# A change to a kernel

A Trainium2 kernel in raw Bass. Each change is traced through the code before it is run; then its result is given, and at the end why.

## The inputs

From the reference program:

~~~python
D_MODEL = 1024
BATCH = 1
SEQ = 256
DEPTH = 2
N_A_LAYERS = DEPTH // 2
N_B_LAYERS = DEPTH - N_A_LAYERS
POOL_WINDOWS = (2, 4, 8, 16)
N_POOL_GROUPS = len(POOL_WINDOWS)
POOL_GROUP = D_MODEL // N_POOL_GROUPS
HEAD_DIM = 128
N_HEADS = D_MODEL // HEAD_DIM
MOBA_BLOCK = 256
MOBA_TOPK = 3
Q_CHUNK = 64
D_FF = ((8 * D_MODEL // 3 + 255) // 256) * 256
ROPE_THETA = 10000.0
EPS = 1e-6
N_SUBLAYERS = 3
N_MOD = 3 * N_SUBLAYERS
MACARON_WEIGHT = 0.5
DEPTH_2 = 1
CHUNK = 64
Q_BLOCK = 128
SSM_WIDTH = 1024
SSM_GROUP = 16
SSM_GROUPS = SSM_WIDTH // SSM_GROUP
SSM_STATE = 64
DT_MIN = 1e-3
DT_MAX = 1e-1
MLA_HEADS = 16
QK_NOPE = 64
QK_ROPE = 32
V_HEAD = 64
Q_LORA = 256
KV_LORA = 256
MLA_WIDTH = MLA_HEADS * V_HEAD
ROPE_BASE = 10000.0
IN_SPLITS = (SSM_WIDTH, SSM_WIDTH, Q_LORA, KV_LORA, QK_ROPE, MLA_WIDTH, D_MODEL, D_MODEL)
IN_WIDTH = sum(IN_SPLITS)
_drawn_inputs = setup_inputs
def setup_inputs(seed=0):
    out = dict(first_inputs(seed))
    for name, value in second_inputs(seed + 1).items():
        if name != "x":
            out[name + "_2"] = value
    return out
def setup_inputs(seed=0):
    import zlib
    import numpy as np
    out = dict(_drawn_inputs(seed))
    spreads = {}
    factors = {'kv_norm': 5.585,
     'k_norm': 8.0,
     'q_norm': 8.0,
     'b_ada_2': 5.838,
     'g_pre_2': 8.0,
     'ssm_log_dt_2': 31.88,
     'ssm_a_re_2': 64.0,
     'ssm_a_im_2': 24.328,
     'ssm_b_re_2': 36.48,
     'ssm_b_im_2': 36.208,
     'ssm_c_re_2': 35.024,
     'ssm_c_im_2': 37.456,
     'b_glu_2': 64.0,
     'g_q_norm_2': 8.0,
     'g_kv_norm_2': 8.0,
     'g_post_2': 64.0}
    for name, (base, spread) in spreads.items():
        noise = np.random.default_rng([zlib.crc32(name.encode()), seed]).standard_normal(out[name].shape)
        drawn = base * np.exp(spread * noise) if base else spread * noise
        out[name] = __import__('jax').numpy.asarray(drawn.astype(out[name].dtype))
    for name, factor in factors.items():
        out[name] = (out[name] * factor).astype(out[name].dtype)
    return out
~~~

## The kernel

This version passes the check below. Parts that the changes do not touch are left out, as marked.

~~~python
from contextlib import ExitStack
import numpy as np
import concourse.bass as bass
from concourse import mybir
F32 = mybir.dt.float32
F32R = mybir.dt.float32r
I32 = mybir.dt.int32
ALU = mybir.AluOpType
ACT = mybir.ActivationFunctionType
AX = mybir.AxisListType.X
P = 128
D = 1024
KT = D // P
T = 256
FFN_TILES = 22
# ... lines 16 to 24 left out
UNIT, N_UNITS = {}, 0
for _name, _n in PHASES:
    UNIT[_name] = N_UNITS
# ... lines 28 to 36 left out
M_LAYER = [0, 88]
M_KV, M_2 = 72, 160
N_MOD = 184
# ... lines 40 to 46 stand in the diff
    OWNER += {"x": ["d", "a"], "y": ["a", "d"]}.get(_who, [_who] * 2) * (_n // 2) + [_who] * (_n % 2)
TILE_UNITS = {"pool": None, "qup": ("qup", 0, 2), "kvup": ("kvup", 0, 3)}
FINISHED, _parts = {}, 0
# ... lines 50 to 80 left out
NCH = T // STEP
CH = 8
LAGS = STEP + 1
OUT_AT = [1, 3, 6, 8, 11]
V_AT = {2: (0, 1, 2, 3), 5: (4, 5), 10: (6, 7)}
# ... lines 86 to 92 stand in the diff
    return TILE["att2+zm"] + 2 * g
LATE = (1, 2, 3)
LATE_STAGE = {1: 2, 2: 3, 3: 6}
def head_unit(f, n):
    return (UNIT["head2"] if f == 2 else FFN_BASE[f]) + n
def g_unit(f, j):
    return (head_unit(f, 0) if j < 2 else FFN_BASE[f]) + (2 * j if j < 2 else 3 * j - (2 if f in LATE else 1))
# ... lines 100 to 105 left out
def rows_before(stage):
    return KT * sum(n not in LATE_STAGE.values() for n in range(stage))
def build_program(nc, stream, gstream, c_rows_d, k_tab_d, vecs_d, cons_d, mask2_d, band_d, xin, pos_d, ssm_bw, ssm_bn, ssm_c, out):
    with ExitStack() as ctx:
        def sb(name, shape, dt=F32):
            return ctx.enter_context(nc.sbuf_tensor(name, shape, dt))
        def sem(name):
            return ctx.enter_context(nc.semaphore(name))
# ... lines 114 to 123 left out
        a_hi, a_lo = as_hi[:, :, 0:T], as_lo[:, :, 0:T]
# ... lines 125 to 133 left out
        coef = sb("coef", [P, 9, 32])
        mods = sb("mods", [P, N_MOD])
        eps_root = sb("eps_root", [P, 1])[:]
        att_s = sb("att_s", [P, 2, 16])
# ... lines 138 to 140 left out
        arena = sb("arena", [P, 23936])
# ... lines 142 to 146 left out
        def region(kb, shape):
            return region_at(kb * 256, shape)
        rx = region(36, [T])
# ... lines 150 to 158 left out
        t_buf = region(56, [KT, T])
# ... lines 160 to 193 left out
            return gel_pairs[:, f // 2, 0, (f % 2) * T:(f % 2 + 1) * T]
        def gel_at(f):
            return gel_pairs[:, f // 2, 1, (f % 2) * T:(f % 2 + 1) * T]
# ... lines 197 to 209 stand in the diff
            return nc.dram_tensor(name, shape, F32, kind="Internal").ap()
        a_dram = scratch("a_dram", (32, 2 * P))
        w_dram = scratch("w_dram", (STEP - 1, KT, P, P))
# ... lines 213 to 218 stand in the diff
        used = sem("used")
        g_quarter = [[sem(f"g_quarter{i}{q}") for q in range(4)] for i in range(2)]
        g_done = sem("g_done")
# ... lines 222 to 226 left out
        c_in, mask_in, out_st = sem("c_in"), sem("mask_in"), sem("out_st")
        a_turned, a_copied, a_stored, a_in = sem("a_turned"), sem("a_copied"), sem("a_stored"), sem("a_in")
        bw_in, w_made, w_stored, ba_in = sem("bw_in"), sem("w_made"), sem("w_stored"), sem("ba_in")
        ca_done, bn_in, k_done, k_copied = sem("ca_done"), sem("bn_in"), sem("k_done"), sem("k_copied")
        k_made, k_stored, tt_clear, tt_in = sem("k_made"), sem("k_stored"), sem("tt_clear"), sem("tt_in")
        u_stored, u_in, gel_stored, gel_in = sem("u_stored"), sem("u_in"), sem("gel_stored"), sem("gel_in")
# ... lines 233 to 239 stand in the diff
        shift_cols, sq_pair, scaled_done, late_hh = sem("shift_cols"), sem("sq_pair"), sem("scaled_done"), sem("late_hh")
        shifts_out = sem("shifts_out")
# ... lines 242 to 254 left out
        af_done, ah_done, al_done = sem("af_done"), sem("ah_done"), sem("al_done")
# ... lines 256 to 259 left out
        bu_done, bu_free, zz_done = sem("bu_done"), sem("bu_free"), sem("zz_done")
        y_done, gel_done, gv_done = sem("y_done"), sem("gel_done"), sem("gv_done")
        zm_done, glm_done = sem("zm_done"), sem("glm_done")
        zero_cols = sem("zero_cols")
        fin_done = sem("fin_done")
        done_sem = {"used": used, "part": part_done}
        def wait_tile(eng, o):
            which, n = FINISHED[o]
            eng.wait_ge(done_sem[which], n)
        def wait_freed(eng, o):
            who, n = freed_count(o)
            eng.wait_ge(freed[who], n)
        def vec(name, a=0, n=1):
            return vecs[:, VEC[name] + a:VEC[name] + a + n]
        def con(name, n):
            return cons[:, CON[name]:CON[name] + n]
        ident, ones = con("ident", P), con("ones", P)
        cos1, sin1 = con("cos1", T), con("sin1", T)
        STAGE = [(M_LAYER[0], 8 + M_LAYER[0], ("norm_g", 0)), (24, 32, ("norm_g", 8)), (48, 56, ("norm_g", 16)),
                 (88, 96, ("norm_g", 24)), (M_KV, M_KV + 8, ("kv_norm", 0)), (112, 120, ("norm_g", 32)),
                 (136, 144, ("norm_g", 40)), (M_2, M_2 + 8, ("g_pre", 0))]
        N_STAGES = len(STAGE)
# ... lines 282 to 285 left out
        def load_unit(sp, u, slot, i=0):
# ... lines 287 to 289 left out
        def split_hi(act, u, i=0):
            act.wait_ge(landed[u % LAND], i * (16 * 12 // LAND) + 16 * (u // LAND + 1))
            if u >= RING:
                act.wait_ge(used, i * 12 + (u - RING + 1))
            nc.scalar.copy(w_hi[:, u % RING], land[:, u % LAND]).then_inc(hi_done, 1)
        def split_lo(dve, u, i=0):
            dve.wait_ge(hi_done, i * 12 + (u + 1))
            nc.vector.tensor_tensor(w_lo[:, u % RING], land[:, u % LAND], w_hi[:, u % RING].bitcast(F32),
                                    ALU.subtract).then_inc(lo_done, 1)
        def products(pe, outs, pairs, start=True, stop=True, **kw):
            last = None
            for n, (lh, ll, rh, rl) in enumerate(pairs):
                first, end = start and n == 0, stop and n == len(pairs) - 1
                nc.tensor.matmul(outs, lh, rh, start=first, stop=False, **kw)
                nc.tensor.matmul(outs, lh, rl, start=False, stop=False, **kw)
                last = nc.tensor.matmul(outs, ll, rh, start=False, stop=end, **kw)
            return last
        def w_tile(u, a, n):
            return w_hi[:, u % RING, a:a + n], w_lo[:, u % RING, a:a + n]
        block = ctx.enter_context(nc.Block())
        @block.sync
        def _(sp):
# ... lines 312 to 318 left out
            def units(name, n):
# ... lines 320 to 397 left out
            sp.dma_start(con("mask", 3 * P), mask2_d).then_inc(mask_in, 16)
            units("lat", 4)
            units("kr", 1)
# ... lines 401 to 404 left out
            units("u", 6)
            units("qup", 4)
# ... lines 407 to 412 stand in the diff
            sp.wait_ge(tt_clear, 1)
            k_rows = k_dram.rearrange("f (j g p) m -> g p (f j) m", j=4, g=2)
# ... lines 415 to 439 left out
            for k in range(4):
# ... lines 441 to 443 left out
                sp.wait_ge(gel_done, 2 * k + 2)
# ... lines 445 to 450 left out
                load_unit(sp, u, u % LAND)
                u += 1
# ... lines 453 to 466 stand in the diff
                for k in range(KT):
                    pe.wait_ge(sq_done, KT * n + k + 1)
                    m = nc.tensor.matmul(nrm[:, 0:T], ones, t_buf[:, k], start=(k == 0), stop=(k == KT - 1))
                m.then_inc(nrm_done, 1)
            def keep_busy(n, rows=cos1, n_out=7):
                for _ in range(n):
                    nc.tensor.matmul(yT[n_out], ones, rows, start=True, stop=True)
            def column_unit(u, o, hi, lo, split_sem=None, before=0, n_out=P):
                wait_bank(pe, o)
                pe.wait_ge(lo_done, u + 1)
                for k in range(KT):
                    if split_sem is not None:
                        pe.wait_ge(split_sem, before + k + 1)
                    pair = (*w_tile(u, k * n_out, n_out), hi[:, k], lo[:, k])
                    m = products(pe, tiles[0:n_out, o % 2, 0:T], [pair], start=(k == 0), stop=(k == KT - 1))
                m.then_inc(used, 1)
            def first_units(u, outs, hi, lo, before, fresh=(0, 1, 2), paired=True, between=None):
# ... lines 484 to 488 left out
                pe.wait_ge(lo_done, u + (2 if paired else 1))
# ... lines 490 to 493 left out
                for c in range(2 if paired else 1, 3):
                    pe.wait_ge(lo_done, u + c + 1)
# ... lines 496 to 510 left out
            def late_columns(u, o, hi, lo, sem_, before, late=1):
                early = KT - late
                for c in range(2):
                    wait_bank(pe, o + c)
                    pe.wait_ge(lo_done, u + c + 1)
                    for k in range(early):
                        if c == 0:
                            pe.wait_ge(sem_, before + k + 1)
                        products(pe, tiles[:, (o + c) % 2, 0:T], [(*w_tile(u + c, k * P, P), hi[:, k], lo[:, k])],
                                 start=(k == 0), stop=False)
                for c in range(2):
                    for k in range(early, KT):
                        if c == 0:
                            pe.wait_ge(sem_, before + k + 1)
                        m = products(pe, tiles[:, (o + c) % 2, 0:T],
                                     [(*w_tile(u + c, k * P, P), hi[:, k], lo[:, k])], start=False, stop=(k == KT - 1))
                    m.then_inc(used, 1)
# ... lines 528 to 692 left out
            for part, bank_done in enumerate((v_bank, k_bank)):
                for k in range(KT):
# ... lines 695 to 698 left out
                    for tt in range(2):
                        rows = (x_hi[:, k, tt * P:(tt + 1) * P], x_lo[:, k, tt * P:(tt + 1) * P])
# ... lines 701 to 757 left out
            def o_rows(h):
# ... lines 759 to 768 left out
                m.then_inc(used, 1)
# ... lines 770 to 794 left out
            for h in range(3, HEADS_1):
# ... lines 796 to 798 left out
                o_rows(h - 3)
                values1(h)
            for h in range(HEADS_1 - 3, HEADS_1):
                o_rows(h)
# ... lines 803 to 809 stand in the diff
                    pe.wait_ge(ca_done, STEP)
                for jj in range(4):
                    for r in range(2):
                        m = nc.tensor.matmul(acc4[32 * jj:32 * jj + 32, 3, 64 * f:64 * f + 64], bn[:, r, 4 * f + jj],
# ... lines 814 to 817 left out
            for f in range(KT):
                lag_step(f)
# ... lines 820 to 825 stand in the diff
                for k in range(2):
                    pe.wait_ge(lsq_done, 2 * q + k + 1)
                    m = nc.tensor.matmul(nrm[:, q * T:(q + 1) * T], ones, lat_sq[:, 2 * q + k], start=(k == 0),
                                         stop=(k == 1))
            m.then_inc(lsum_done, 1)
            for n in range(2, 6):
                column_unit(UNIT["u"] + n, TILE["u"] + n, x_hi, x_lo)
            for n in range(4):
                u = UNIT["qup"] + n
                pe.wait_ge(lo_done, u + 1)
                if n == 0:
                    pe.wait_ge(al_done, 2)
                for pair in range(2):
# ... lines 839 to 844 left out
                    m.then_inc(used if pair else part_done, 1)
            def kvup_unit(n):
                u = UNIT["kvup"] + n
                pe.wait_ge(lo_done, u + 1)
                if n == 0:
                    pe.wait_ge(al_done, 4)
# ... lines 851 to 865 left out
                m.then_inc(used, 1)
            for n in range(3):
                kvup_unit(n)
            def beside(g):
                if g < 0:
                    for n in range(2):
                        column_unit(UNIT["u2"] + n, TILE["u2"] + n, x_hi, x_lo)
# ... lines 873 to 878 stand in the diff
            def state_in(f):
                if f == 0:
# ... lines 881 to 884 left out
                for jj in range(4):
                    for r in range(2):
                        for g in range(2):
                            rows, c = slice(64 * g, 64 * g + 64), r * T + jj * NCH
# ... lines 889 to 891 left out
            def state_out(f):
                if f == 0:
                    pe.wait_ge(tt_in, 16 * 2 * STEP)
                if f % 2 == 0:
                    pe.wait_ge(zz_done, f // 2 + 1)
                if f >= 2:
                    pe.wait_ge(gel_done, f - 1)
                z = ssm_z[(f // 2) % 2]
                for jj in range(4):
                    j, jz = 4 * f + jj, 4 * (f % 2) + jj
                    for g in range(2):
                        rows = slice(64 * g, 64 * g + 64)
# ... lines 904 to 918 left out
            late_columns(UNIT["glu"], TILE["glu"], a_hi, a_lo, al_done, 12, 2)
            for n in range(2, 16):
                column_unit(UNIT["glu"] + n, TILE["glu"] + n, a_hi, a_lo)
# ... lines 922 to 935 stand in the diff
            def link(ins):
                chain[0] += 1
                ins.then_inc(act_s, 1)
                act.wait_ge(act_s, chain[0])
# ... lines 940 to 942 left out
            def squares(n, ready, last_unit=None, beside=None):
                nc.scalar.activation(eps_root, con("eps", 1), ACT.Sqrt)
                for k in range(KT):
                    ready(k)
                    nc.scalar.square(t_buf[:, k], x[:, k]).then_inc(sq_done, 1)
                    if beside is not None and k < KT - 1:
                        split_hi(act, beside + k)
                act.wait_ge(nrm_done, n + 1)
                nc.scalar.activation(rx, nrm[:, 0:T], ACT.Sqrt, bias=con("eps", 1), scale=1.0 / D).then_inc(rt_done, 1)
# ... lines 952 to 958 left out
            def norm_hi_tile(stage, k, t, hi):
                act.wait_ge(t_done, rows_before(stage) + k + 1)
                nc.scalar.activation(hi[:, k], t[:, k], ACT.Identity,
                                     bias=coef[:, stage, 8 + k:9 + k]).then_inc(xh_done, 1)
            def late_rows(f, stage, n, ready, before=None, after=None):
                nc.scalar.activation(eps_root, con("eps", 1), ACT.Sqrt)
                for k in range(KT):
                    ready(k)
                    nc.scalar.activation(late_in[f][0][:, k, 0:T], x[:, k], ACT.Identity,
                                         scale=coef[:, stage, k:k + 1]).then_inc(xh_done, 1)
# ... lines 969 to 979 stand in the diff
                    nc.scalar.activation(eps_root, con("eps", 1), ACT.Silu)
            def late_shifts(f, j, i, per, a=0, n=2):
                act.wait_ge(used, i * 3 * per + ((u_unit(f, j) if a + n > 1 else g_unit(f, j)) + 1))
                b = 2 * (j % 2) + a
                nc.scalar.copy(shift_s[:, j % 2, a:a + n], quad[:, b:b + n, T]).then_inc(shifts_out, 1)
            def late_silu(f, j, i, per):
                act.wait_ge(shifts_out, i * per + ((FFN_TILES + 1) * LATE.index(f) + j + 1))
                act.wait_ge(scaled_done, i * per + (FFN_TILES * LATE.index(f) + j + 1))
                nc.scalar.activation(gate_up[:, j % 2, 0], gate_up[:, j % 2, 0], ACT.Silu,
                                     bias=shift_s[:, j % 2, 0:1]).then_inc(silu_done, 1)
            def late_hi(f, j, i, per):
                nd = OWNER[:TILE[f"ffn{f}"]].count("d")
                act.wait_ge(freed["d"], i * per + (nd + j + 1))
                act.wait_ge(used, i * 3 * per + (FFN_BASE[f] + 3 * j) if j or per else head_unit(f, 0))
                nc.scalar.copy(h_hi[:, j % 2], gate_up[:, j % 2, 1]).then_inc(late_hh, 1)
# ... lines 995 to 1029 left out
            def key_steps(part, m):
# ... lines 1031 to 1036 left out
                elif (part, m) == (1, 0):
                    nc.scalar.activation(q_r[:, 0], q_r[:, 0], ACT.Sqrt, bias=con("eps", 1),
                                         scale=1.0 / HEAD_DIM).then_inc(k_rooted, 1)
                elif part == 1 and m >= 2 or part == 2 and m < 2:
                    act.wait_ge(k_factor, 1)
                    n = 4 * (part - 1) + m - 2
                    for c, tt, head in cols[4 * n:4 * n + 4]:
                        nc.scalar.activation(k_raw[:, tt, head], k_raw[:, tt, head], ACT.Identity,
                                             scale=q_r[:, 0, c:c + 1]).then_inc(k_scaled, 1)
# ... lines 1046 to 1067 left out
            def evacuate(o, src, dst, func=ACT.Copy, **kw):
                wait_tile(act, o)
                nc.scalar.activation(dst, src, func, **kw).then_inc(freed["a"], 1)
            def tile_of(name, n):
                return tiles[:, (TILE[name] + n) % 2, 0:T]
            def exps(n, g, ws, scale):
                sm, pt = ws[g % 2]
                act.wait_ge(mx_done, n + 1)
                for h in range(2):
                    for qt, cols in SEEN:
                        r = 2 * qt + h
                        nc.scalar.activation(sm[:, h, cols], sm[:, h, cols], ACT.Exp, bias=att_s[:, g % 2, 4 + r:5 + r],
                                             scale=scale, accum_out=att_s[:, g % 2, 8 + r:9 + r]).then_inc(ex_done, 1)
# ... lines 1081 to 1153 left out
            def q_root(half):
                act.wait_ge(q_sums, half + 1)
                c = 3 * P + 8 * half
                nc.scalar.activation(q_r[:, 0, 8 * half:8 * half + 8], nrm[:, c:c + 8], ACT.Sqrt, bias=con("eps", 1),
                                     scale=1.0 / HEAD_DIM).then_inc(q_roots, 1)
            def exp_head(h):
                act.wait_ge(shift1, h + 1)
                for qt, cols in ((0, slice(0, P)), (1, slice(P, 3 * P))):
                    nc.scalar.activation(sm1[:, h % 4, cols], sm1[:, h % 4, cols], ACT.Exp,
                                         bias=att1_s[:, 1, h % 2, qt:qt + 1], scale=q_r[:, 1, 2 * h + qt:2 * h + qt + 1],
                                         accum_out=att1_s[:, 2, h % 2, qt:qt + 1]).then_inc(exp1, 1)
# ... lines 1165 to 1204 left out
            squares(6, lambda k: act.wait_ge(x_upd, 4 * KT + k + 1), UNIT["lat"] + 3)
            norm_hi(7)
            act.wait_ge(k_done, 1)
            nc.scalar.copy(ksb.rearrange("p f m -> p (f m)"), acc4[:, 3]).then_inc(k_copied, 1)
            next_unit = [UNIT["lat"] + 4]
            def ahead(n=1):
                for _ in range(n):
                    if next_unit[0] < N_UNITS:
                        split_hi(act, next_unit[0])
                        next_unit[0] += 1
            for n in range(4):
                evacuate(TILE["lat"] + n, third if n == 2 else tile_of("lat", n), lat_raw[:, n])
                ahead()
                wait_freed(act, TILE["lat"] + n)
                nc.scalar.square(lat_sq[:, n], lat_raw[:, n]).then_inc(lsq_done, 1)
            wait_tile(act, TILE["kr"])
            nc.scalar.copy(kr_buf[64:96, 0], tile_of("kr", 0)[64:96])
            nc.scalar.copy(kr_buf[64:96, 1], tile_of("kr", 0)[96:P]).then_inc(freed["a"], 1)
            ahead()
            def u_evacuate(name, n, f):
# ... lines 1225 to 1236 stand in the diff
                        nc.scalar.copy(a_hi[:, k], lat_n[:, k]).then_inc(ah_done, 1)
            for n in range(4):
                ahead()
# ... lines 1240 to 1305 left out
            for n in range(KT):
                if n >= 2:
                    act.wait_ge(gv_done, n - 1)
                evacuate(TILE["glu"] + 2 * n, tile_of("glu", 2 * n), sig_t[:, n % 2], ACT.Sigmoid,
                         bias=vec("b_glu", 8 + n))
                if n < KT - 1:
                    ahead(2)
                if n >= 1:
                    act.wait_ge(gv_done, n)
                    nc.scalar.copy(x_hi[:, n - 1], gel_at(n - 1)).then_inc(xh_done, 1)
            act.wait_ge(gv_done, KT)
            nc.scalar.copy(x_hi[:, 7], gel_at(7)).then_inc(xh_done, 1)
            ahead(2)
            nc.scalar.activation(eps_root, con("eps", 1), ACT.Sqrt)
            for n in range(KT):
# ... lines 1321 to 1333 stand in the diff
            blocks = [G_PRE]
            V = nc.vector
            def link(ins):
                chain[0] += 1
                ins.then_inc(dve_s, 1)
                dve.wait_ge(dve_s, chain[0])
            def g_part(b, q, vector, i=0):
                rows = g_land[:, b % 2, q]
                dve.wait_ge(g_quarter[b % 2][q], i * 16 + 16 * (b // 2 + 1))
                V.scalar_tensor_tensor(out=rows, in0=rows, scalar=1.0, in1=c_rows[vector], op0=ALU.mult, op1=ALU.mult,
                                       accum_out=mods[:, bass.ds(i * 8 + (4 * b + q), 1)]).then_inc(g_done, 1)
# ... lines 1345 to 1347 left out
            def hidden(f, j, i, per):
# ... lines 1349 to 1354 left out
                if j >= 2 or per:
                    dve.wait_ge(used, i * 12 + (FFN_BASE[f] + 3 * (j - 2) + 4 + 1))
# ... lines 1357 to 1371 left out
            def late_hidden(f, j, i, per):
                nd = OWNER[:TILE[f"ffn{f}"]].count("d")
                dve.wait_ge(silu_done, i * per + (FFN_TILES * f + j + 1))
                V.scalar_tensor_tensor(out=gate_up[:, j % 2, 1], in0=gate_up[:, j % 2, 1],
                                       scalar=shift_s[:, j % 2, 1:2], in1=gate_up[:, j % 2, 0],
                                       op0=ALU.add, op1=ALU.mult).then_inc(freed["d"], 1)
# ... lines 1378 to 1388 left out
            def late_rows(f, stage, n):
                hi, lo = late_in[f]
                for k in range(KT):
                    dve.wait_ge(xh_done, KT * stage + k + 1)
                    V.scalar_tensor_tensor(out=lo[:, k, 0:T], in0=x[:, k], scalar=coef[:, stage, k:k + 1],
                                           in1=hi[:, k, 0:T].bitcast(F32), op0=ALU.mult,
                                           op1=ALU.subtract).then_inc(xl_done, 1)
                for k in range(0, KT, 2):
# ... lines 1397 to 1405 stand in the diff
                if isinstance(weight, float):
                    link(V.tensor_scalar(coef[:, stage, 16:24], coef[:, stage, 24:32], 1.0, weight, ALU.add, ALU.mult))
                else:
                    link(V.scalar_tensor_tensor(out=coef[:, stage, 16:24], in0=coef[:, stage, 24:32], scalar=1.0,
                                                in1=weight, op0=ALU.add, op1=ALU.mult))
            def norm_coef(stage):
                sh, sc, (gname, g0) = STAGE[stage]
                dve.wait_ge(g_done, 4 * blocks[0])
                link(V.tensor_tensor(coef[:, stage, 24:32], mods[:, sc:sc + 8], vec("bias", sc, 8), ALU.add))
                link(V.scalar_tensor_tensor(out=coef[:, stage, 0:8], in0=coef[:, stage, 24:32], scalar=1.0,
                                            in1=vec(gname, g0, 8), op0=ALU.add, op1=ALU.mult))
                V.tensor_tensor(coef[:, stage, 8:16], mods[:, sh:sh + 8], vec("bias", sh, 8),
                                ALU.add).then_inc(coef_done, 1)
                dve.wait_ge(coef_done, stage + 1)
            def root(n):
                dve.wait_ge(rt_done, n + 1)
                link(V.reciprocal(rx, rx))
# ... lines 1423 to 1427 left out
            def norm_tile(stage, k, t, factor=rx):
                V.scalar_tensor_tensor(out=t[:, k], in0=x[:, k], scalar=coef[:, stage, k:k + 1], in1=factor,
                                       op0=ALU.mult, op1=ALU.mult).then_inc(t_done, 1)
            def norm_lo(stage, k, t, hi, lo):
                n = stage
                dve.wait_ge(xh_done, KT * n + k + 1)
                dve.wait_ge(t_done, rows_before(stage) + k + 1)
                V.scalar_tensor_tensor(out=lo[:, k], in0=t[:, k], scalar=coef[:, stage, 8 + k:9 + k],
                                       in1=hi[:, k].bitcast(F32), op0=ALU.add, op1=ALU.subtract).then_inc(xl_done, 1)
            def update(k, src, stage, signal):
                V.scalar_tensor_tensor(out=x[:, k], in0=src, scalar=coef[:, stage, 16 + k:17 + k], in1=x[:, k],
                                       op0=ALU.mult, op1=ALU.add).then_inc(signal, 1)
# ... lines 1440 to 1454 left out
            def out_part(n):
# ... lines 1456 to 1741 left out
            for k in range(KT):
                if k < KT - 2:
                    dve.wait_ge(y_bank, 9 + k // 2 + 1)
                else:
                    dve.wait_ge(used, UNIT["o"] + HEADS_1)
# ... lines 1747 to 1751 left out
            def ahead(n=1):
                for _ in range(n):
                    if next_unit[0] < N_UNITS:
                        split_lo(dve, next_unit[0])
                        next_unit[0] += 1
            def a_part(k, src, ah, signal):
                dve.wait_ge(ah_done, ah)
                V.tensor_tensor(a_lo[:, k], src, a_hi[:, k].bitcast(F32), ALU.subtract).then_inc(signal, 1)
# ... lines 1760 to 1762 left out
            ahead(3)
            dve.wait_ge(k_copied, 1)
            for f in range(KT):
                m = V.scalar_tensor_tensor(out=ksb[:, f, 0:16], in0=con("eye16", 16), scalar=vec("ssm_d", f),
                                           in1=ksb[:, f, 0:16], op0=ALU.mult, op1=ALU.add)
            m.then_inc(k_made, 1)
# ... lines 1769 to 1775 stand in the diff
                    ahead()
                if n == 2:
                    dve.wait_ge(lrt_done, 1)
                    for q, (name, k0) in enumerate((("g_q", 0), ("g_kv", 2))):
                        half = rh[:, q * T:(q + 1) * T]
                        link(V.reciprocal(half, half))
                        for k in range(2):
                            V.scalar_tensor_tensor(out=lat_n[:, k0 + k], in0=lat_raw[:, k0 + k], scalar=vec(name, k),
                                                   in1=half, op0=ALU.mult, op1=ALU.mult).then_inc(af_done, 1)
# ... lines 1785 to 1788 left out
                if n == 4:
# ... lines 1790 to 1793 left out
                    V.tensor_tensor(kr_buf[96:P, 0], rope_t[R, 0, 0], rope_t[R, 0, 1], ALU.add).then_inc(kr_done, 1)
            def q2_turn(g):
                o = TILE["qup"] + g
                wait_tile(dve, o)
                V.tensor_tensor(q2[:, 2 * g:2 * g + 2], tiles[:, o % 2].rearrange("p (h t) -> p h t", h=2),
                                q_tab.unsqueeze(1).to_broadcast([P, 2, T]), ALU.mult).then_inc(freed["d"], 1)
# ... lines 1800 to 1830 left out
            def ssm_part(n):
# ... lines 1832 to 1854 left out
                else:
                    rows = lambda t: t.rearrange("p (j c) -> p j c", c=NCH)[:, :, 0:NCH - 1]
# ... lines 1857 to 1872 left out
            for i, (nm, n) in enumerate(GATES):
# ... lines 1874 to 1877 left out
                if nm == "glm":
                    wait_freed(dve, TILE["glm"] + n)
# ... lines 1880 to 1886 left out
            for n in range(KT):
                wait_tile(dve, TILE["glu"] + 2 * n + 1)
                wait_freed(dve, TILE["glu"] + 2 * n)
                V.scalar_tensor_tensor(out=gel_at(n), in0=tiles[:, (TILE["glu"] + 2 * n + 1) % 2, 0:T],
                                       scalar=vec("b_glu", n), in1=sig_t[:, n % 2], op0=ALU.add,
                                       op1=ALU.mult).then_inc(freed["d"], 1)
                wait_freed(dve, TILE["glu"] + 2 * n + 1)
# ... lines 1894 to 1896 left out
                for k in range(max(n - 1, 0), n if n < KT - 1 else KT):
                    dve.wait_ge(xh_done, KT * N_STAGES + k + 1)
                    V.tensor_tensor(x_lo[:, k], gel_at(k), x_hi[:, k].bitcast(F32), ALU.subtract).then_inc(xl_done, 1)
            ahead(2)
            for n in range(KT):
                wait_tile(dve, TILE["brs"] + n)
                V.tensor_tensor(gel_at(n), tiles[:, (TILE["brs"] + n) % 2, 0:T], gs_t[:, n],
                                ALU.mult).then_inc(freed["d"], 1)
                wait_freed(dve, TILE["brs"] + n)
                V.tensor_tensor(mrg[:, n], mrg[:, n], gel_at(n), ALU.add).then_inc(af_done, 1)
                if n < KT - 1:
                    ahead()
                if n:
# ... lines 1910 to 1926 stand in the diff
            G = nc.gpsimd
            def link(ins):
                chain[0] += 1
                ins.then_inc(pool_s, 1)
                pool.wait_ge(pool_s, chain[0])
            def cmul(out_, a, b, tmp, last=None):
# ... lines 1933 to 1941 left out
                else:
                    m.then_inc(last, 1)
# ... lines 1944 to 2041 left out
def columns(w):
    k, n = w.shape
    return w.reshape(k // P, P, n // P, P).transpose(2, 1, 0, 3).reshape(n // P, P, -1)
def turned(w):
    return np.concatenate([w, w[..., -16:], w[..., -32:-16]], axis=-1)
def ffn_units(f, w_in, w_out):
    gate_up, rows = columns(w_in), w_out.reshape(FFN_TILES, P, D)
# ... lines 2049 to 2057 left out
def constants():
# ... lines 2059 to 2078 left out
    rows, t = np.arange(P)[:, None], np.arange(T)[None, :]
# ... lines 2080 to 2091 left out
def kernel(**inp):
# ... lines 2093 to 2097 left out
    parts = [
# ... lines 2099 to 2108 left out
        a["w_kv_up_2"][0].reshape(2, P, 4, 512).transpose(2, 1, 0, 3).reshape(4, P, -1),
        columns(w_in2[:, 768:1024]),
        columns(w_in2[:, 2592:3616]),
        columns(w_in2[:, 1024:2048]),
        columns(a["w_br_mla_2"][0]),
        columns(w_in2[:, 4640:5664]),
# ... lines 2115 to 2121 stand in the diff
    gstream = np.concatenate([blocks(a["ada_w"][0]), blocks(a["kv_ada_w"]), blocks(a["ada_w"][1]),
                              blocks(a["w_ada_2"][0])])
    bias = np.concatenate([a["ada_b"][0], a["kv_ada_b"], a["ada_b"][1], a["b_ada_2"][0]])
    states = lambda v: v.reshape(32, P).T
# ... lines 2126 to 2148 left out
    arrays = {
        "stream": stream, "gstream": gstream, "c_rows": np.concatenate([a["c"], a["c_2"]]),
        "k_tab": k_tab, "vecs": vecs, "cons": cons, "mask2": mask2, "band": band,
        "x_t": a["x"][0].T.reshape(KT, P, T).transpose(1, 0, 2),
        "pos": np.tile(a["positions_2"], (64, 1)).astype(np.int32), "ssm_bw": ssm_bw,
        "ssm_bn": ssm_bn, "ssm_c": ssm_c,
    }
    arrays = {name: np.ascontiguousarray(v) for name, v in arrays.items()}
# ... lines 2157 to 2163 stand in the diff
~~~

## The check

Each version is built for the chip and then run in the instruction-level simulator with its race detector on. The run must end, and the outputs must be finite and agree with the reference within bounds. A version can fail by a data race, a semaphore race, a deadlock, NaN or inf, wrong values, a read of memory that it has not written, or a refusal by the build. The simulator fills memory that was never written with NaN and refuses most reads of bytes that still belong to an earlier tile. The race detector takes semaphore waits and drains, with what follows from them, as order. Queue order serves between TensorE's matmuls and transposes, except in the row-tile case below; on another engine it does not order a compute instruction's write after an earlier compute instruction's read, whatever the distance. It also counts as data races, when nothing orders them, two engines on one PSUM bank and 32-partition quadrant, reads included; two matmuls from different row tiles of one tiling mode into one bank and quadrant; and two Pool instructions in which different Q7 cores both read or both write the same 16 partitions, the cores being counted from each operand's start partition. A wait on an engine's compute instruction covers its earlier compute instructions. Most reads of SBUF or PSUM bytes last written under another tensor's name are refused, padding included.

## Change 1, to the kernel above

~~~diff
--- before.py
+++ after.py
@@ -40,7 +40,7 @@
 TILES = [("ffn0", 22, "d"), ("pool", 8, "d"), ("ffn1", 22, "d"), ("ffn2", 22, "d"),
          ("ffn3", 22, "d"), ("lat", 4, "a"), ("kr", 1, "a"),
          ("u", 6, "a"), ("qup", 8, "d"), ("kvup", 12, "a"), ("u2", 2, "a"), ("att2+zm", 16, "x"), ("zs", 8, "a"),
-         ("brm", 8, "a"), ("glm", 8, "a"), ("gls", 8, "a"), ("glu", 16, "y"), ("brs", 8, "d"), ("out", 8, "a")]
+         ("brm", 8, "a"), ("glm", 8, "a"), ("gls", 8, "a"), ("glu", 16, "y"), ("brs", 8, "d")]
 TILE, OWNER = {}, []
 for _name, _n, _who in TILES:
     TILE[_name] = len(OWNER)
@@ -86,7 +86,6 @@
 Y_AT = [8, 14, 20, 26]
 HI_AT = {19: (0, 1, 2, 3), 26: (4, 5)}
 GATES = [(_name, _n) for _name in ("zs", "brm", "glm", "gls") for _n in range(KT)]
-LAST = [(0, 4), (4, 6), (6, 8)]
 def zm_tile(n):
     return TILE["att2+zm"] + 2 * n + 1
 def att2_tile(g):
@@ -197,13 +196,15 @@
         zs_t = region(40, [KT, T])
         mrg = region(48, [KT, T])
         gs_t = region(16, [KT, T])
-        o_raw = region(8, [KT, T])
+        o_rows, post_row = region(8, [2, D]), region(56, [D])
+        out_sums, out_part, out_root = att_s[:, 0, 0:4], att_s[:, 1, 0:2], att_s[:, 1, 2:4]
         acc4 = ctx.enter_context(nc.psum_tensor("acc4", [P, 4, 512], F32))
         quad = ctx.enter_context(nc.psum_tensor("quad", [P, 4, 512], F32))
         tiles, nrm, av_bank = quad[:, 0:2], quad[:, 2], quad[:, 3]
         yT = [acc4[:, n // 2, (n % 2) * T:(n % 2 + 1) * T] for n in range(KT)]
         y_out = [nrm, av_bank]
         third = acc4[:, 0, 0:T]
+        x_turned = [av_bank, acc4[:, 1], acc4[:, 2], acc4[:, 0]]
         late_sum = acc4[:, 3, 0:T]
         qacc = [acc4[:, h % 4, (h // 4) * T:(h // 4 + 1) * T] for h in range(HEADS_1)]
         def scratch(name, shape):
@@ -213,6 +214,7 @@
         u_dram = scratch("u_dram", (KT, P, T))
         k_dram = scratch("k_dram", (KT, P, STEP * 16))
         g_dram = scratch("g_dram", (KT, P, T))
+        post_dram = scratch("post_dram", (P, KT))
         landed = [sem(f"landed{i}") for i in range(LAND)]
         hi_done = sem("hi_done")
         lo_done = sem("lo_done")
@@ -233,7 +235,10 @@
         freed = {"d": sem("freed_d"), "a": sem("freed_a")}
         part_done = sem("part_done")
         x_upd = sem("x_upd")
-        sq_sum = sem("sq_sum")
+        x_turn, x_home = sem("x_turn"), sem("x_home")
+        post_made, post_stored, post_in = sem("post_made"), sem("post_stored"), sem("post_in")
+        out_bank, out_squared = sem("out_bank"), sem("out_squared")
+        out_rooted, out_weighed = sem("out_rooted"), sem("out_weighed")
         sq_done, nrm_done, rt_done = sem("sq_done"), sem("nrm_done"), sem("rt_done")
         t_done, xh_done, xl_done = sem("t_done"), sem("xh_done"), sem("xl_done")
         silu_done, hh_done, h_done = sem("silu_done"), sem("hh_done"), sem("h_done")
@@ -407,6 +412,8 @@
             sp.wait_ge(k_made, 1)
             sp.dma_start(k_dram.rearrange("f c m -> c f m"), ksb).then_inc(k_stored, 16)
             units("kvup", 4)
+            sp.wait_ge(post_made, 1)
+            sp.dma_start(post_dram, coef[:, 8, 0:8]).then_inc(post_stored, 16)
             units("u2", 2)
             units("zm", 4)
             sp.wait_ge(k_stored, 16)
@@ -453,14 +460,23 @@
                 sp.wait_ge(gel_stored, 128 * (k + 1))
                 sp.dma_start(gel_pairs[:, k, 1].rearrange("p (f t) -> p f t", f=2),
                              g_dram[2 * k:2 * k + 2].rearrange("f c t -> c f t")).then_inc(gel_in, 16)
+            sp.wait_ge(zz_done, 4)
+            sp.wait_ge(post_stored, 16)
+            sp.dma_start(post_row, post_dram.rearrange("c k -> (c k)").unsqueeze(0).to_broadcast([P, D])).then_inc(post_in, 16)
             for u in range(u, N_UNITS):
                 load_unit(sp, u, u % LAND)
-            for n, (a, b) in enumerate(LAST):
-                sp.wait_ge(fin_done, n + 1)
-                sp.dma_start(out[:, a:b], x[:, a:b]).then_inc(out_st, 16)
-            sp.wait_ge(out_st, 16 * len(LAST))
+            for b in range(4):
+                half = slice((b % 2) * 512, (b % 2 + 1) * 512)
+                sp.wait_ge(fin_done, b + 1)
+                sp.dma_start(out[:, b // 2, half], o_rows[:, b // 2, half]).then_inc(out_st, 16)
+            sp.wait_ge(out_st, 16 * 4)
         @block.tensor
         def _(pe):
+            def turn_rows(k):
+                for tt in range(2):
+                    c = (2 * (k % 2) + tt) * P
+                    m = nc.tensor.transpose(x_turned[k // 2][:, c:c + P], x[:, k, tt * P:(tt + 1) * P], ident)
+                m.then_inc(x_turn, 1)
             def sum_squares(n):
                 if n:
                     pe.wait_ge(rt_done, n)
@@ -803,7 +819,8 @@
             late_head(3, 6)
             ffn_late(3)
             sum_squares(6)
-            keep_busy(3)
+            for k in (0, 1, 2, 3, 4, 5, 7):
+                turn_rows(k)
             def lag_step(f):
                 if f == 0:
                     pe.wait_ge(bn_in, 16)
@@ -820,6 +837,8 @@
             first_columns(UNIT["lat"], TILE["lat"], KT * 7)
             column_unit(UNIT["lat"] + 3, TILE["lat"] + 3, x_hi, x_lo)
             column_unit(UNIT["kr"], TILE["kr"], x_hi, x_lo)
+            wait_freed(pe, TILE["lat"] + 2)
+            turn_rows(6)
             for n in range(2):
                 column_unit(UNIT["u"] + n, TILE["u"] + n, x_hi, x_lo)
             for q in range(2):
@@ -873,6 +892,7 @@
                 else:
                     column_unit(UNIT["zm"] + g, zm_tile(g), x_hi, x_lo)
             pe.wait_ge(k_copied, 1)
+            pe.wait_ge(x_home, 4)
             attention(0, 8, att2_tile, q2, k2, v2, P, V_2, ws2, lambda g: (
                 wait_freed(pe, TILE["qup"] + g), pe.wait_ge(kb_done, 1), wait_freed(pe, TILE["kvup"] + (11 if g > 1 else 2))), beside,
                       lambda: kvup_unit(3))
@@ -922,14 +942,24 @@
             late_columns(UNIT["brs"], TILE["brs"], x_hi, x_lo, xl_done, KT * N_STAGES)
             for n in range(2, KT):
                 column_unit(UNIT["brs"] + n, TILE["brs"] + n, x_hi, x_lo)
-            late_columns(UNIT["out"], TILE["out"], a_hi, a_lo, al_done, 20)
-            for n in range(2, KT):
-                column_unit(UNIT["out"] + n, TILE["out"] + n, a_hi, a_lo)
-            pe.wait_ge(rt_done, 7)
-            pe.wait_ge(sq_sum, KT - 2)
-            nc.tensor.matmul(nrm[:, 0:T], ones, t_buf[:, 0], start=True, stop=False)
-            pe.wait_ge(sq_done, KT * 8)
-            nc.tensor.matmul(nrm[:, 0:T], ones, t_buf[:, KT - 1], start=False, stop=True).then_inc(nrm_done, 1)
+            def out_rows(units, tt, c, last=False):
+                rows = []
+                for n in units:
+                    u, k = UNIT["out"] + n, slice(tt * P, (tt + 1) * P)
+                    rows.append((a_hi[:, n, k], a_lo[:, n, k], *w_tile(u, c * 512, 512)))
+                return products(pe, acc4[:, 2 * tt + c], rows, start=units[0] == 0, stop=last)
+            for n in range(KT - 2):
+                pe.wait_ge(lo_done, UNIT["out"] + n + 1)
+                pe.wait_ge(al_done, 20 + n + 1)
+                for tt in range(2):
+                    for c in range(2):
+                        m = out_rows([n], tt, c)
+                m.then_inc(used, 1)
+            pe.wait_ge(lo_done, UNIT["out"] + KT)
+            pe.wait_ge(al_done, 20 + KT)
+            for tt in range(2):
+                for c in range(2):
+                    out_rows([KT - 2, KT - 1], tt, c, last=True).then_inc(out_bank, 1)
         @block.scalar
         def _(act):
             chain = [0]
@@ -969,11 +999,11 @@
                 for k in range(KT):
                     nc.scalar.square(t_buf[:, k], x[:, k]).then_inc(sq_done, 1)
                 split_hi(act, head_unit(f, 3))
-                split_hi(act, head_unit(f, 4))
                 if before is not None:
                     before()
                 act.wait_ge(nrm_done, n + 1)
                 nc.scalar.activation(rx_late, late_sum, ACT.Sqrt, bias=con("eps", 1), scale=1.0 / D).then_inc(rt_done, 1)
+                split_hi(act, head_unit(f, 4))
                 if after is not None:
                     after()
                 else:
@@ -1225,12 +1255,17 @@
                 evacuate(TILE[name] + n, tile_of(name, n).rearrange("p (c t) -> p t c", t=STEP),
                          uT[:, f].rearrange("p (t c) -> p t c", t=STEP))
                 ahead()
+            def row_home(n):
+                act.wait_ge(x_turn, 8 if n == 3 else 2 * n + 2)
+                nc.scalar.copy(x[:, 2 * n:2 * n + 2].rearrange("p k t -> p (k t)"), x_turned[n]).then_inc(x_home, 1)
             for n in range(6):
                 u_evacuate("u", n, n)
                 if n == 1:
                     act.wait_ge(lsum_done, 1)
                     nc.scalar.activation(rh[:], nrm[:], ACT.Sqrt, bias=con("eps", 1),
                                          scale=1.0 / 256).then_inc(lrt_done, 1)
+                if n < 4:
+                    row_home(n)
                 if n in (2, 3):
                     for k in (2 * n - 4, 2 * n - 3):
                         act.wait_ge(af_done, k + 1)
@@ -1321,13 +1356,20 @@
                 ahead()
                 act.wait_ge(af_done, 12 + n + 1)
                 nc.scalar.copy(a_hi[:, n], mrg[:, n]).then_inc(ah_done, 1)
-            for n in range(KT):
-                wait_tile(act, TILE["out"] + n)
-                nc.scalar.square(t_buf[:, n], tile_of("out", n)).then_inc(sq_done, 1)
-                evacuate(TILE["out"] + n, tile_of("out", n), o_raw[:, n], ACT.Identity, scale=coef[:, 8, n:n + 1])
-                ahead()
-            act.wait_ge(nrm_done, 8)
-            nc.scalar.activation(rx, nrm[:, 0:T], ACT.Sqrt, bias=con("eps", 1), scale=1.0 / D).then_inc(rt_done, 1)
+            ahead(KT)
+            for tt in range(2):
+                for c in range(2):
+                    b = 2 * tt + c
+                    act.wait_ge(out_bank, b + 1)
+                    nc.scalar.activation(t_buf[:, 2 * b:2 * b + 2].rearrange("p k t -> p (k t)"), acc4[:, b], ACT.Square,
+                                         accum_out=out_sums[:, b:b + 1]).then_inc(out_squared, 1)
+                    act.wait_ge(out_squared, b + 1)
+                    if c == 0:
+                        link(nc.scalar.activation(out_part[:, tt:tt + 1], out_sums[:, b:b + 1], ACT.Identity,
+                                                  bias=con("eps", 1), scale=1.0 / D))
+                    else:
+                        nc.scalar.activation(out_root[:, tt:tt + 1], out_sums[:, b:b + 1], ACT.Sqrt,
+                                             bias=out_part[:, tt:tt + 1], scale=1.0 / D).then_inc(out_rooted, 1)
         @block.vector
         def _(dve):
             chain = [0]
@@ -1397,9 +1439,9 @@
                     dve.wait_ge(sq_done, KT * n + k + 2)
                     V.tensor_tensor(t_buf[:, k], t_buf[:, k], t_buf[:, k + 1], ALU.add).then_inc(sq_pair, 1)
                 split_lo(dve, head_unit(f, 3))
-                split_lo(dve, head_unit(f, 4))
                 dve.wait_ge(rt_done, n + 1)
                 link(V.reciprocal(rx_late, rx_late))
+                split_lo(dve, head_unit(f, 4))
             def gate_coef(stage, col, weight):
                 dve.wait_ge(g_done, 4 * blocks[0])
                 link(V.tensor_tensor(coef[:, stage, 24:32], mods[:, col:col + 8], vec("bias", col, 8), ALU.add))
@@ -1769,7 +1811,7 @@
             ahead(2)
             dve.wait_ge(g_done, 4 * N_G)
             link(V.tensor_tensor(coef[:, 8, 24:32], mods[:, 176:184], vec("bias", 176, 8), ALU.add))
-            link(V.tensor_tensor(coef[:, 8, 0:8], coef[:, 8, 24:32], vec("g_post", 0, 8), ALU.mult))
+            V.tensor_tensor(coef[:, 8, 0:8], coef[:, 8, 24:32], vec("g_post", 0, 8), ALU.mult).then_inc(post_made, 1)
             R = slice(64, 96)
             for n in range(6):
                 if n != 2:
@@ -1910,17 +1952,36 @@
                     a_part(n - 1, mrg[:, n - 1], 28 + n, al_done)
             a_part(7, mrg[:, 7], 36, al_done)
             ahead(KT + 1)
-            dve.wait_ge(sq_done, KT * 7 + 1)
-            for n in range(1, KT - 1):
-                dve.wait_ge(sq_done, KT * 7 + n + 1)
-                V.tensor_tensor(t_buf[:, 0], t_buf[:, 0], t_buf[:, n], ALU.add).then_inc(sq_sum, 1)
-                dve.wait_ge(sq_sum, n)
-            root(7)
-            for n, (a, b) in enumerate(LAST):
-                V.tensor_tensor(o_raw[:, a:b], o_raw[:, a:b], rx.unsqueeze(1).to_broadcast([P, b - a, T]),
-                                ALU.mult).then_inc(t_done, 1)
-                dve.wait_ge(t_done, rows_before(N_STAGES) + n + 1)
-                V.tensor_tensor(x[:, a:b], x[:, a:b], o_raw[:, a:b], ALU.add).then_inc(fin_done, 1)
+            def bank_rows(b):
+                return o_rows[:, b // 2, (b % 2) * 512:(b % 2 + 1) * 512]
+            def out_weigh(b):
+                dve.wait_ge(out_squared, b + 1)
+                k0 = 4 * (b % 2)
+                V.tensor_tensor(bank_rows(b).rearrange("p (k c) -> p k c", k=4),
+                                acc4[:, b].rearrange("p (k c) -> p k c", k=4),
+                                post_row.rearrange("p (c k) -> p k c", k=KT)[:, k0:k0 + 4], ALU.mult).then_inc(out_weighed, 1)
+            def out_factor(tt):
+                dve.wait_ge(out_rooted, tt + 1)
+                link(V.reciprocal(out_root[:, tt:tt + 1], out_root[:, tt:tt + 1]))
+            def out_finish(b):
+                tt, c = divmod(b, 2)
+                rows = bank_rows(b).rearrange("p (k t) -> p k t", k=4)
+                dve.wait_ge(out_weighed, b + 1)
+                V.scalar_tensor_tensor(out=rows, in0=rows, scalar=out_root[:, tt:tt + 1],
+                                       in1=x[:, 4 * c:4 * c + 4, tt * P:(tt + 1) * P],
+                                       op0=ALU.mult, op1=ALU.add).then_inc(fin_done, 1)
+            dve.wait_ge(x_home, 4)
+            dve.wait_ge(post_in, 16)
+            out_weigh(0)
+            out_weigh(1)
+            out_factor(0)
+            out_finish(0)
+            out_weigh(2)
+            out_finish(1)
+            out_weigh(3)
+            out_factor(1)
+            out_finish(2)
+            out_finish(3)
         @block.gpsimd
         def _(pool):
             chain = [0]
@@ -2115,7 +2176,7 @@
         columns(w_in2[:, 3616:4640]),
         columns(a["w_glu_2"][0]).reshape(2, KT, P, WIDTH)[::-1].transpose(1, 0, 2, 3).reshape(16, P, WIDTH),
         columns(a["w_br_ssm_2"][0]),
-        columns(a["w_out_2"][0]),
+        a["w_out_2"][0].reshape(KT, P, D),
     ]
     stream = np.concatenate(parts)
     blocks = lambda w: w.reshape(D, -1, 4, P).transpose(1, 3, 2, 0)
@@ -2157,7 +2218,7 @@
     nc = bacc.Bacc("TRN2", target_bir_lowering=False, num_devices=1)
     args = [nc.dram_tensor(f"in_{name}", v.shape, mybir.dt.from_np(v.dtype), kind="ExternalInput").ap()
             for name, v in arrays.items()]
-    out = nc.dram_tensor("out_t", (P, KT, T), F32, kind="ExternalOutput").ap()
+    out = nc.dram_tensor("out_t", (P, 2, D), F32, kind="ExternalOutput").ap()
     build_program(nc, *args, out)
     r = run_bass_kernel_spmd(nc, [{f"in_{name}": v for name, v in arrays.items()}], core_ids=[0])
-    return r.results[0]["out_t"].transpose(1, 0, 2).reshape(D, T).T.reshape(1, T, D)
+    return r.results[0]["out_t"].transpose(1, 0, 2).reshape(1, T, D)
~~~

### Trace

1. Diff, in order.
- `TILES`: drops `("out", 8, "a")`, so `TILE`/`OWNER` shrink at the tail. `LAST` goes.
- Buffers: `o_rows = region(8, [2, D])`, `post_row = region(56, [D])`. `out_sums`, `out_part` and `out_root` sit in `att_s`. `x_turned` = quad bank 3 and acc4 banks 1, 2, 0. `post_dram` is new.
- Semaphores: x_turn, x_home, post_made, post_stored, post_in, out_bank, out_squared, out_rooted, out_weighed. `sq_sum` goes.
- sync: coef column 8 to `post_dram`, broadcast to `post_row`, four output stores.
- tensor: `turn_rows` for 0-5 and 7, then 6. `keep_busy(3)` goes, `x_home` is awaited before attention, and `out_rows` fills acc4.
- scalar: the split of unit 4 moves, `row_home` is added, and the tail squares into `t_buf`.
- vector: the split moves, `post_made` is added, and the tail is weigh, factor, finish.
- host: `w_out_2` layout and output shape.

2. Do the transposes see finished x, and free banks? `turn_rows` follows `sum_squares(6)`, whose `pe.wait_ge(sq_done, ...)` follows ACT squares gated by `act.wait_ge(x_upd, 4 * KT + k + 1)`. The DVE updates that read yT in acc4 and wrote x are therefore complete, as are earlier ACT reads of quad bank 3. Input, identity and output are fp32, and only TensorE writes the bank. Ordered.

3. Bank 0 is shared with `third`. k=7 gives c = 256 and 384, columns 256..511, while `third` is columns 0..255. A later start=True on `third` clears bits, not data, as the Trainium skill's PSUM page puts it, so the k=7 values remain. k=6 writes columns 0..255 only after `wait_freed(pe, TILE["lat"] + 2)`, and ACT's evacuation supplies that count. PE needs no later ACT step to reach it, so no cycle.

4. `row_home`: waits are 2, 4, 6, 8. The x_turn increments arrive in the order k = 0,1,2,3,4,5,7,6, so counts 2, 4, 6 match banks 0..2 of the list and 8 matches all. Overwriting x: DVE's `norm_tile` reads were passed through `t_done`, awaited by `norm_hi(7)`. ACT's own square reads went through sq_done, PE and `nrm_done`. PE's reads are covered by x_turn. Layout: x[p, k, tt*128+c] becomes feature 128k+c of token 128tt+p, which is what `x[:, 4 * c:4 * c + 4, tt * P:(tt + 1) * P]` in `out_finish` needs. Attention's use of bank 3 waits for `x_home` 4. The hidden bodies of the kvup units cannot be inspected.

5. Moved splits in `late_rows`: ACT now splits unit 4 after `nrm_done`, and DVE after `rt_done`. The printed sum needs the squares and pair sums, both issued before. No cycle is visible in the printed lines.

6. Post weights: the column-8 write increments `post_made`; SP waits and stores [128, 8] as (c k). The read-back waits for `post_stored` 16. `post_row` viewed "(c k) -> k c" gives weight k*128+c in each partition, which agrees with the row layout. DVE waits for `post_in` 16 before reading. Correct when it lands.

7. Where does `post_row` live, and who else writes there? `region(kb, shape)` is `region_at(kb * 256, shape)`, so 56 starts at float 14336. `post_row` is 1024 floats, 14336..15359. The printed `t_buf = region(56, [KT, T])` starts at the same 14336 and is 2048 floats long. So `t_buf[:, 0:4]` is exactly `post_row`.

8. Does the new tail write `t_buf[:, 0:4]`? Yes: `nc.scalar.activation(t_buf[:, 2 * b:2 * b + 2]..., acc4[:, b], ACT.Square, ...)`. b=0 writes floats 14336..14847, b=1 writes 14848..15359, b=2 and 3 write the 4 KiB above. The first two squares erase the weights.

9. Is the DMA write ordered with the b=0 square? Only DVE waits for `post_in`, after its last splits and `a_part` calls. ACT's b=0 waits for `out_bank` 1. PE reaches that through `lo_done` and `al_done`, both incremented by DVE before the `post_in` wait. No wait on `post_in` orders the two writes.

10. Is DVE's read ordered with the b=1 square? `out_weigh(0)` waits for `out_squared` 1, then reads `post_row` with stride 8 for all 128 c, floats up to about 1019, thus both halves. ACT at b=1 waits for `out_bank` 2, after `out_squared` 1 and its own `link`. Nothing from DVE holds it. Read and write overlap with no edge, a race. Even on a favourable schedule, b=0 has always replaced weights 0..511 with squares before `out_weigh(0)` begins, so values would be wrong too.

11. Could a later rebinding of `t_buf` undo this? Lines after its definition are partly left out, yet the same name serves the norm code and the removed tail. The printed binding stands.

12. Remaining tail. `out_rows` puts tokens on output partitions and 512 features in one bank; start applies only for unit 0, and the last pass adds units 6 and 7 per bank. `out_bank` 1..4 each gate ACT, and DVE reads a bank only after `out_squared`, so no bank meets two engines. `out_part` holds sum/D + eps, and `out_root` adds the second sum/D: the mean is right. `out_weigh` has one PSUM input, legal on VectorE. `o_rows` at 8..16 KiB replaces `o_raw` there. The names `o_rows` in the tensor block and `out_part` in the vector block are function-local and shadow harmlessly. Output stores wait for `fin_done` 1..4, matching the finish order 0, 1, 2, 3.

13. Ranking: everything up to the last projection traces clean. The overlap of `post_row` with `t_buf[:, 0:4]` comes first: the b=0 square against the broadcast DMA, then the b=1 square against `out_weigh(0)`. The second lacks an ordering edge on every schedule. Wrong values follow from the same overlap, but only show in the final comparison. The race detector should report first.

Verdict before the run: it fails with a data race (chance of passing: 4 in 100).

### Result

The version failed with a data race.

~~~text
RaceCondition: Single-core race (core 0)
WRITE(arena) without proper synchronization with prior op READ(arena) which is DVE instruction #1477, but this WRITE is only synchronized with DVE instructions through #1476.
Prior Instruction I-16949 : DVE TensorTensor wait:S[out_squared]>=1 out=[dt.float32@arena_set+2048:[[23936, 128], [1, 512]]] in=[dt.float32@acc4_set:[[2048, 128], [1, 512]], dt.float32@arena_set+14336:[[23936, 128], [1, 4], [8, 128]]] op=AluOpType.mult  update:S[out_weighed]++1
Current Instruction I-13992 : ACT Activation wait:S[out_bank]>=2 out=[dt.float32@arena_set+14848:[[23936, 128], [1, 512]], dt.float32@att_s_set+1:[[32, 128], [1, 1]]] in=[dt.float32@acc4_set+512:[[2048, 128], [1, 512]], 0, 1, 0] func=ActivationFunctionType.Square  update:S[out_squared]++1
~~~

## Trying a fix

Step 10 found this: the message's ACT Square at arena+14848, waiting on `out_bank`>=2, overwrites `post_row` that DVE #1477 reads from 14336. All four scrap squares must leave 14336..15359; `t_buf[:, 4:8]` is beyond it, which also removes step 9's overlap.

~~~diff
--- before.py
+++ after.py
@@ -1362,5 +1362,5 @@
                     b = 2 * tt + c
                     act.wait_ge(out_bank, b + 1)
-                    nc.scalar.activation(t_buf[:, 2 * b:2 * b + 2].rearrange("p k t -> p (k t)"), acc4[:, b], ACT.Square,
+                    nc.scalar.activation(t_buf[:, 4 + 2 * c:6 + 2 * c].rearrange("p k t -> p (k t)"), acc4[:, b], ACT.Square,
                                          accum_out=out_sums[:, b:b + 1]).then_inc(out_squared, 1)
                     act.wait_ge(out_squared, b + 1)
~~~

The squares now write floats 15360..16383, clear of `post_row`, and only their accumulator outputs are used. Squares 2 and 3 rewrite the places of squares 0 and 1, but ACT waits for `out_squared` after each, so those writes are ordered. The remaining risk is a fault the race hid in the last weighing or in the values, or a left-out line that writes `post_row` earlier; the printed lines show neither. Chance of passing: 88 in 100.

The patched version passed the check.

The run confirms that the race is gone and the outputs agree; the patched version was not run on a chip. The patch cures the fault and gives up no overlap, since ACT already waited between squares. "All four scrap squares must leave 14336..15359" is false: squares 2 and 3 wrote 15360..16383. Untried: each square could instead go to its own bank's part of `o_rows`, which `out_weigh` overwrites after `out_squared`.

## Why change 1 failed

The check's rule decides: only semaphore waits and drains order two engines, and between the squares ACT waits for nothing that follows `out_weigh(0)`: `out_bank` comes from TensorE, which waits for no weighing. Before the change the weights stayed in `coef`, outside the arena, where no square could reach them.

A chip would likely be harmed too (not run): the Trainium skill's overview calls unsynchronised concurrent access a real hazard.

The trace in hindsight. The verdict was right. Steps 7 and 10 decided it.

Step 13 ranked "the b=0 square against the broadcast DMA" first. The message names the b=1 square against `out_weigh(0)`; the DMA pair was not reported. The patched version lacks both, since the squares no longer touch `post_row`.

Step 11 had to assume that no left-out line rebinds `t_buf`. The message's offsets settle that doubt.

To carry over. When a change places a new buffer in a shared arena, compute its range in elements and compare it with every buffer whose uses are not ordered before its load or after its last read, including scratch outputs that only an `accum_out` needs.
